# A change to a kernel

A Trainium2 kernel in raw Bass. Each change is traced through the code before it is run; then its result is given, and at the end why.

## The inputs

From the reference program:

~~~python
D_MODEL = 1024
BATCH = 1
SEQ = 256
DEPTH = 2
DEC_BATCH = 8
DEC_SEQ = 1
PAST_LEN = 1024
PAGE_SIZE = 128
N_EVEN = (DEPTH + 1) // 2
N_ODD = DEPTH // 2
H_A = 8
HD_A = 64
GDN_CONV = 4
GDN_CHUNK = 64
H_B = 8
DK_B = 64
DV_B = 64
HGRN_CHUNK = 32
H_C = 8
HD_C = 64
MOBA_BLOCK = 256
MOBA_TOPK = 3
MOBA_QBLOCK = 64
N_BUCKETS = 32
MAX_DISTANCE = 128
S5_GROUPS = 32
S5_GROUP_CH = 16
S5_STATE = 64
N_MEM = 256
MEM_H = 4
MEM_HD = 128
D_FF = 2816
FFN_CONV = 3
EPS = 1e-6
EV_IN = 4 * H_A * HD_A + 2 * H_A + H_B * (2 * DK_B + 2 * DV_B)
OD_IN = 3 * H_C * HD_C + S5_GROUPS * S5_GROUP_CH
EV_OUT = H_A * HD_A + H_B * DV_B
OD_OUT = H_C * HD_C + S5_GROUPS * S5_GROUP_CH
kernel_name = 'hybrid_gdn_hgrn2_moba_s5_decoder_step'
~~~

The reference program's inputs, by name, type and shape:

~~~text
x_prompt: float32 [1, 256, 1024]
x_sample: float32 [8, 1, 1024]
state_gdn_conv: float32 [1, 8, 3, 1536]
state_gdn: float32 [1, 8, 8, 64, 64]
state_hgrn: float32 [1, 8, 8, 64, 64]
cache_moba_k: float32 [1, 80, 128, 8, 64]
cache_moba_v: float32 [1, 80, 128, 8, 64]
state_s5_re: float32 [1, 8, 32, 64]
state_s5_im: float32 [1, 8, 32, 64]
cache_mem_k: float32 [2, 8, 256, 4, 128]
cache_mem_v: float32 [2, 8, 256, 4, 128]
state_ffn_conv: float32 [2, 8, 2, 2816]
page_table: int32 [8, 8]
mem_prompt: float32 [1, 256, 1024]
rel_bias: float32 [32, 8]
hgrn_lb_raw: float32 [3, 512]
norm_mix: float32 [2, 1024]
norm_mem: float32 [2, 1024]
norm_memkv: float32 [2, 1024]
norm_ffn: float32 [2, 1024]
mem_wq: float32 [2, 1024, 512]
mem_wkv: float32 [2, 1024, 1024]
mem_gq: float32 [2, 128]
mem_gk: float32 [2, 128]
mem_wo: float32 [2, 512, 1024]
ffn_w_gu: float32 [2, 1024, 5632]
ffn_conv_w: float32 [2, 3, 2816]
ffn_conv_b: float32 [2, 2816]
ffn_w_down: float32 [2, 2816, 1024]
ev_w_in: float32 [1, 1024, 4112]
ev_w_out: float32 [1, 1024, 1024]
gdn_conv_w: float32 [1, 4, 1536]
gdn_A_log: float32 [1, 8]
gdn_dt_bias: float32 [1, 8]
gdn_norm: float32 [1, 64]
hgrn_norm: float32 [1, 64]
od_w_in: float32 [1, 1024, 2048]
od_w_out: float32 [1, 1024, 1024]
moba_gq: float32 [1, 64]
moba_gk: float32 [1, 64]
s5_A_re: float32 [1, 32, 64]
s5_A_im: float32 [1, 32, 64]
s5_log_dt: float32 [1, 32]
s5_B_re: float32 [1, 32, 64, 16]
s5_B_im: float32 [1, 32, 64, 16]
s5_C_re: float32 [1, 32, 16, 64]
s5_C_im: float32 [1, 32, 16, 64]
s5_D: float32 [1, 32, 16]
s5_glu_w: float32 [1, 512, 1024]
~~~

## The kernel

This version passes the check below. Parts that the changes do not touch are left out, as marked.

~~~python
import math
from contextlib import ExitStack
import numpy as np
import concourse.bass as bass
from concourse import mybir
F32 = mybir.dt.float32
I32 = mybir.dt.int32
R32 = mybir.dt.float32r
ALU = mybir.AluOpType
ACT = mybir.ActivationFunctionType
AX = mybir.AxisListType.X
D = 1024
KC = D // 128
L = 256
NS = 8
T = L + NS
H = 8
HC = 4
HD = 64
CHK = 128
NCH = L // CHK
HCK = 32
MH = 4
NM = 256
DFF = 2816
FT = DFF // 128
PAGES = 8
POOL_PAGES = 80
NT = 16
LS = L // 2
EPS = 1e-6
BIG = -1.0e30
LEV = 6
HB = CHK // 2
SLOTS = 4
SLOTW = FT * 128
# ... lines 37 to 39 left out
VEC = {}
# ... lines 41 to 45 left out
    VEC[_name] = _off
    _off += _w
VECW = _off
CON = {}
_off = 0
# ... lines 51 to 57 stand in the diff
def constants():
    c = np.zeros((128, CONW), np.float32)
    p = np.arange(128)
    def put(name, a):
        c[:a.shape[0], CON[name]:CON[name] + a.shape[1]] = a
# ... lines 63 to 74 left out
    for h in range(H):
        c[h, CON["selh"] + 128 * h:CON["selh"] + 128 * (h + 1)] = 1.0
        at = CON["selc"] + 64 * h
# ... lines 78 to 82 left out
    for j in range(512):
        dist = j - 255
        c[32 if dist < 0 else bucket(dist), CON["hotx"] + j] = 1.0
    for k in range(1024):
        c[bucket(1024 - k), CON["hots"] + k] = 1.0
# ... lines 88 to 95 stand in the diff
    def lin(name, tiles, per_slot, cols, first=0, after=None):
        for m in range(first, tiles):
# ... lines 98 to 104 left out
    def stream(name, i, cols, last):
        if last is None:
            used[0] += 1
            last = ("used", used[0])
        slots.append(("w" if name[0] == "c" else "page", name, i, cols, last))
        slot_of[(name, i)] = len(slots) - 1
# ... lines 111 to 130 left out
    def attend(name, n, between):
        for i in range(n + 2):
            if i < n:
                order.append(("S", name, i))
            between(i, 0)
            if 0 <= i - 1 < n:
                order.append(("PT", name, i - 1))
            between(i, 1)
            if 0 <= i - 2 < n:
                order.append(("O", name, i - 2))
# ... lines 141 to 198 left out
    def key_pages(i):
        for n in (2 * i, 2 * i + 1):
            stream("pk", n, 2048, ("sc", "moba", n // 4) if n % 4 == 3 else None)
        if n % 4 == 3:
            order.append(("sc", "moba", n // 4))
    def inputs(m):
        if m == 0:
            order.append(("ss", "mix", 1))
        if m == 2:
# ... lines 208 to 215 stand in the diff
        if part:
# ... lines 217 to 242 stand in the diff
    order.append(("ss", "memkv", 1))
# ... lines 244 to 247 left out
def build(nc, A):
    order, slots, slot_of = make_plan()
# ... lines 250 to 259 left out
    for s, (kind, _, _, _, _) in enumerate(slots):
        seen[s % SLOTS] += 16 * (4 if kind == "page" else 1)
        slot_value.append(seen[s % SLOTS])
    with ExitStack() as ctx:
# ... lines 264 to 272 left out
        def bank(key):
            return banks[no[key] % NBANK]
        def blocks(key, n=4, p0=0, p1=128):
            return bank(key)[p0:p1, 0:n * 128].rearrange("p (n k) -> p n k", n=n)
        con = sb("con", [128, CONW])
        vec = sb("vec", [128, VECW])
        pages = sb("pages_sb", [1, NS * PAGES], I32)
        ring, ring_r = split_sb("ring", [128, SLOTS, SLOTW])
# ... lines 281 to 283 left out
        mix, mix_r = split_sb("mix", [128, KC, T])
# ... lines 285 to 296 left out
        relb = sb("relb", [64, H])
# ... lines 298 to 301 left out
        WORK = 22600
        work, work_r = split_sb("work", [128, WORK])
        def place(at, *dims, of=None):
            n = int(np.prod(dims))
            assert at + n <= WORK, (at, n)
            v = (work if of is None else of)[:, at:at + n]
            if len(dims) == 2:
                v = v.rearrange("p (a b) -> p a b", a=dims[0])
            if len(dims) == 3:
                v = v.rearrange("p (a b c) -> p a b c", a=dims[0], b=dims[1])
            if len(dims) == 4:
                v = v.rearrange("p (a b c d) -> p a b c d", a=dims[0], b=dims[1], c=dims[2])
            return v, at + n
        def cst(name, w=128, i=0, p=128):
            return con[0:p, CON[name] + i * w:CON[name] + (i + 1) * w]
# ... lines 317 to 320 left out
        ident, ones, bd = cst("ident"), cst("ones"), cst("bd")
# ... lines 322 to 352 left out
        mx_ready, pp_ready, sel_ready, qz_ready, qz_clear = [
            sem(n) for n in ("mx_ready", "pp_ready", "sel_ready", "qz_ready", "qz_clear")]
# ... lines 355 to 358 left out
        bx_stored, qk_ready, s5h_in = sem("bx_stored"), sem("qk_ready"), sem("s5h_in")
        s5_par, s5_turned, s5_g, s5_end, s5_prod, s5_hs, s5_mats = [
            sem(n) for n in ("s5_par", "s5_turned", "s5_g", "s5_end", "s5_prod", "s5_hs", "s5_mats")]
        eps_ready, relb_ready, s5_gl2 = [sem(n) for n in ("eps_ready", "relb_ready", "s5_gl2")]
# ... lines 363 to 365 left out
        def full(eng, key):
            eng.wait_ge(psum_full, no[key] + 1)
        def drained(eng, key):
            eng.wait_ge(psum_free[no[key] % NBANK], no[key] // NBANK + 1)
        def drain(ins, key):
            return ins.then_inc(psum_free[no[key] % NBANK], 1)
# ... lines 372 to 380 left out
        hnorms = [n for n in norms if n[0] != "ffn"]
# ... lines 382 to 389 stand in the diff
        kb, e = place(e, HC, T)
# ... lines 391 to 397 left out
        ws1, _ = place(e - 2048, HC, NS, HD)
        gs, _ = place(e, 5, T)
        xx, _ = place(e, 4, 256)
# ... lines 401 to 406 left out
        zg, _ = place(WORK - HC * T, HC, T)
        mt, e2 = place(0, 4, 256)
        moff, _ = place(e2, 4, 256)
        sgs, _ = place(0, HC, NS, HD)
# ... lines 411 to 414 left out
        KB, BK, QE, VB, KE, QKD, XX = [3204 + 12 * T + n for n in (0, 4 * T, 8 * T, 12 * T, 16 * T, 16 * T + 3072,
                                                                   16 * T + 5120)]
        zq, _ = place(KB, HC, T)
        zh, _ = place(BK, HC, T)
        zi, _ = place(QE, HC, T)
        zf, _ = place(KE, HC, T)
# ... lines 421 to 423 left out
        lf, _ = place(VB, HC, L)
        bcs, _ = place(2048, HC, L)
# ... lines 426 to 432 left out
        hws2, _ = place(3204, HC, NS, HD)
# ... lines 434 to 436 left out
        hvt, _ = place(XX, NCH, 512)
        hws1, _ = place(XX, HC, NS, HD)
        shs, _ = place(0, HC, NS, HD)
        mh, _ = place(XX + 2048, KC, NM)
# ... lines 441 to 454 left out
        act_, _ = place(0, FT, T)
# ... lines 456 to 467 left out
        zo, e = place(0, 16, T)
        hank, e = place(e, H, 384)
        ovt, e = place(e, 2, 512)
# ... lines 471 to 481 stand in the diff
        s5ab, e = place(e, 2, 4, 128)
        s5ca, e = place(e, 3, NT, 32)
# ... lines 484 to 489 left out
        xs, e2 = place(s0, 2, 2, 2, LS)
        xt5, e2 = place(e2, 2, 2, 2, LS)
        ta, e2 = place(e2, 2, 2, 2, LS)
# ... lines 493 to 515 stand in the diff
        bxs = mixf[0:8, 0:512]
# ... lines 517 to 520 left out
        def _(sp):
            early = CON["neg"]
            sp.dma_start(vec[:, :], A["vec"]).then_inc(vec_in, 16)
            sp.dma_start(x[:, 0:4, :], A["x"][:, 0:4, :]).then_inc(x_in, 16)
            sp.dma_start(x[:, 4:KC, :], A["x"][:, 4:KC, :]).then_inc(x2_in, 16)
            sp.dma_start(con[:, 0:early], A["con"][:, 0:early]).then_inc(con_in, 16)
            for s, (kind, name, i, w, _) in s_slots:
                if s == SLOTS:
                    sp.dma_start(con[:, early:], A["con"][:, early:]).then_inc(con2_in, 16)
                    sp.dma_start(pages[:, :], A["pages"]).then_inc(pages_in, 16)
# ... lines 531 to 553 left out
        def _(pool):
# ... lines 555 to 628 left out
            def ffn_rows(l):
                full(pool, ("lin", f"wo{l}", KC - 1))
                nc.gpsimd.memset(gb[:, :, 0:2], 0.0).then_inc(fpads, 1)
                pool.dma_start(fh, A["fh"][l]).then_inc(fh_in, 16)
                pool.wait_ge(fh_in, 16 * (l + 1))
                for i in range(FT + 2):
# ... lines 635 to 638 left out
                    if i >= 2:
                        pool.wait_ge(ah_ready, l * FT + i - 1)
                        nc.gpsimd.tensor_tensor(act_lo[:, i - 2, :], act_[:, i - 2, :],
                                                act_hi[:, i - 2, :].bitcast(F32), ALU.subtract).then_inc(al_ready, 1)
# ... lines 643 to 646 left out
            ffn_rows(0)
# ... lines 648 to 659 stand in the diff
            store(A["o_v"], zo[:, 8:12, :], kv_stored)
            for i in range(NT // 2):
                pool.wait_ge(s5_g, 4 * (i + 1))
                nc.gpsimd.tensor_copy(hl[:, :, 2 * i:2 * i + 2],
                                      gg[:, i % 2, :, :, LS - 1].rearrange("p n q -> p q n")).then_inc(s5_end, 1)
# ... lines 665 to 670 left out
            for s_, n in ((stored, stores[0]), (hg_stored, 2), (mem_stored, 4), (ffn_stored, 2), (kv_stored, 2)):
                pool.wait_ge(s_, 16 * n)
        @block.scalar
        def _(act):
# ... lines 675 to 680 left out
            def f(out, in_, func, **k):
                if func in (ACT.Ln, ACT.Exp):
                    log_exp_tables()
                elif func not in (ACT.Copy, ACT.Square, ACT.Identity):
                    table[0] = ""
                return nc.scalar.activation(out, in_, func, **k)
# ... lines 687 to 715 left out
            def hn_roots(name, i, w, mean):
                first = hn_no[(name, 0)] + i
# ... lines 718 to 720 left out
                if first:
                    act.wait_ge(hr_ready, first)
                for m in range(2):
                    key = ("hn", name, i + m)
                    drain(f(lnb[:, m, 0:w], bank(key)[:, 0:w], ACT.Ln, scale=mean, bias=epsc), key)
                for m in range(2):
# ... lines 727 to 730 left out
                    f(hr[:, j % 2, 0:w], lnb[:, m, 0:w], ACT.Exp, scale=-0.5).then_inc(hr_ready, 1)
# ... lines 732 to 740 left out
                        hn_roots(name, i - 2, w, mean)
# ... lines 742 to 757 stand in the diff
                        head_exp(name, i)
                    if 0 <= i - 1 < n:
                        head_turned(name, i - 1)
                    if 0 <= i - 2 < n:
                        head_out(name, i - 2, hd)
                    if after:
                        after(i)
            def head_exp(name, i):
                pbuf, _ = att_buf[name]
# ... lines 767 to 769 left out
                for qt in range(2):
                    v = pbuf[:, i % 2, qt * L:(qt + 1) * L]
                    ins = f(v, v, ACT.Exp, bias=smx[:, b, 0, qt:qt + 1], scale=1.0,
                            accum_out=smx[:, b, 1, qt:qt + 1])
                ins.then_inc(p_exp, 1)
            def head_turned(name, i):
                _, ptb = att_buf[name]
# ... lines 777 to 997 left out
            def head_rows(i):
                drained(act, ("lin", "od_in", i))
                return zo[:, i, :]
            def meanwhile(i):
                if i == 2:
                    copy_out(("bx",), bxs, bank(("bx",))[0:8, 0:512])
                    for j in range(2):
                        copy_out(("bs", j), bsp[:, j, :], bank(("bs", j))[:, :])
            headnorm("moba", 8, T, 1.0 / HD, head_rows, meanwhile)
            bx = A["bias_x"]
            act.wait_ge(bx_stored, 16)
# ... lines 1009 to 1039 stand in the diff
                if i >= 2:
                    act.wait_ge(s5_turned, i - 1)
                for m in range(2):
                    key = ("s5x", 2 * i + m)
                    full(act, key)
                    b = bank(key)
                    f(xs[:, i % 2, m].rearrange("p q t -> p (q t)"), b[:, 0:L], ACT.Copy)
# ... lines 1047 to 1058 stand in the diff
                f(ygl[:, c, :], tmpy[:, c, :], ACT.Gelu_apprx_tanh).then_inc(s5_gl2, 1)
            drained(act, ("sx", "moba"))
# ... lines 1061 to 1071 left out
        def _(pe):
            at = [0]
            def begin(key):
                assert order[at[0]] == key, (order[at[0]], key)
                if at[0] >= NBANK:
                    pe.wait_ge(psum_free[at[0] % NBANK], at[0] // NBANK)
                return bank(key)
            def end(ins):
                ins.then_inc(psum_full, 1)
                at[0] += 1
            def mm(out, lhsT, rhs, start=True, stop=True):
                return nc.tensor.matmul(out, lhsT, rhs, start=start, stop=stop, skip_group_check=True)
            def tr(out, in_):
                return nc.tensor.transpose(out, in_, ident)
# ... lines 1086 to 1160 left out
            def attend(name, n, hd, q, k, vt, between):
                for i in range(n + 2):
                    if i < n:
                        head_scores(name, i, hd, q, k)
                    between(i, 0)
                    if 0 <= i - 1 < n:
                        head_turn(name, i - 1)
                    between(i, 1)
                    if 0 <= i - 2 < n:
                        head_values(name, i - 2, hd, vt)
# ... lines 1171 to 1515 left out
            def key_pages(i):
# ... lines 1517 to 1522 left out
                for c in range(HC):
                    for n in pair:
                        s_, j = 4 * (n // 8) + n % 4, n % 4
# ... lines 1526 to 1529 left out
            for m in range(16):
# ... lines 1531 to 1533 left out
                if m == 2:
                    b = begin(("bx",))
                    pe.wait_ge(relb_ready, 2)
                    end(mm(b[0:8, :], relb[0:33, :], cst("hotx", 512, p=33)))
                    for i in range(2):
                        b = begin(("bs", i))
                        o = CON["hots"] + 512 * i
# ... lines 1541 to 1548 stand in the diff
                transposes(("vt", t), [zo[:, 8 + c, t * 128:(t + 1) * 128] for c in range(HC)])
# ... lines 1550 to 1552 left out
            def s5_matrices():
                pe.wait_ge(s5_mats, 1)
                for q in range(2):
                    transposes(("s5ab", q), [tb5[:, q, 4 * c:4 * c + 4, :].rearrange("p n k -> p (n k)") for c in range(4)])
# ... lines 1557 to 1564 stand in the diff
                    drained(pe, ("lin", "od_in", 12 + c))
# ... lines 1566 to 1574 left out
            def pages(i, part):
                if part:
                    return
                if i == 0:
                    b = begin(("self",))
                    pe.wait_ge(qk_ready, 1)
                    for g in range(2):
                        for c in range(HC):
# ... lines 1583 to 1606 stand in the diff
                b = open_(key) if i % 2 == 0 else bank(key)
                if i == 0:
                    pe.wait_ge(s5_hs, 2)
# ... lines 1610 to 1616 stand in the diff
                terms = ((0, 0, 0), (1, 1, 1), (2, 1, 0), (2, 0, 1))
                for w, f_, q in terms:
                    for n in tiles:
# ... lines 1620 to 1626 stand in the diff
                    ins = mm(o(n, L, T), s5c[:, 1, n, :], hsS[:, 1, n, :], False, True)
                if i % 2:
                    close(ins, key)
            def x_pair(i):
                c, pair = i // 2, (2 * i, 2 * i + 1)
                b = [open_(("s5x", n)) for n in pair]
                for q in range(2):
                    for w, f_ in ((s5ab, 0), (s5b, 1)):
                        for m, n in enumerate(pair):
                            js = slice(32 * (n % 4), 32 * (n % 4) + 32)
                            ins = mm(b[m][:, q * LS:(q + 1) * LS], w[js, q, c, :], zo[js, 12 + c, f_:L:2],
# ... lines 1638 to 1647 stand in the diff
                r = [slot("pv", n + m) for m in range(2)]
                for g in range(4):
# ... lines 1650 to 1663 stand in the diff
                drained(pe, ("so", "moba", i))
            pe.wait_ge(sel_ready, SELN["moba"])
            for p in range(2):
                ps = slice(64 * p, 64 * p + 64)
                for c in range(HC):
                    for g in range(2):
# ... lines 1670 to 1677 stand in the diff
            for j in range(H):
                drained(pe, ("O", "moba", j))
            drained(pe, ("sx", "moba"))
# ... lines 1681 to 1694 left out
        def _(dve):
            step = Steps(dve, dve_step)
            V = nc.vector
            def tt(out, a, b, op):
                return V.tensor_tensor(out, a, b, op)
            def stt(out, a, s, b, op0, op1):
                return V.scalar_tensor_tensor(out, a, s, b, op0, op1)
# ... lines 1702 to 1783 left out
            def attend(name, n, hd, scale, after):
                scores, normalise = head_steps(name, hd, scale)
                for i in range(n + 1):
                    if i < n:
                        scores(i)
                    if i >= 1:
                        normalise(i - 1)
                    after(i)
# ... lines 1792 to 1801 left out
            step(V.tensor_copy(relb[0:32, :], cols("relb", H, 0, 0, 32)))
# ... lines 1803 to 1867 left out
                    step(V.tensor_tensor_scan(gs[0:8, 4, ts], cst("ones", p=8), gs[0:8, 1, ts], 0.0, ALU.mult, ALU.add))
# ... lines 1869 to 2108 left out
                    ins = V.tensor_scalar(msel[:, g, :], cst("sel", 4 * MH), msm[:, g, 3:4], None, ALU.mult)
                ins.then_inc(sel_ready, 1)
                full(dve, ("sx", name))
                drain(V.tensor_copy(mix[:, 0:4, L:T], bank(("sx", name))[:, 0:32].rearrange("p (h s) -> p h s", h=MH)),
                      ("sx", name))
# ... lines 2114 to 2176 left out
            dve.wait_ge(r_ready, norms.index(("mix", 1)) + 1)
            def od_in(m):
                key = ("lin", "od_in", m)
# ... lines 2180 to 2188 stand in the diff
            step(ms(sinT[:, :, 0:1], 0.0))
# ... lines 2190 to 2221 left out
            od_in(5)
# ... lines 2223 to 2236 stand in the diff
            qk_norm((4, 5))
            od_in(10)
# ... lines 2239 to 2241 left out
            dve.wait_ge(qz_ready, QZN["moba"] + 1)
# ... lines 2243 to 2246 left out
            for m in range(8, 12):
                drained(dve, ("lin", "od_in", m))
            V.tensor_copy(vs, zo[:, 8:12, L:T])
            for i in range(2):
# ... lines 2251 to 2257 stand in the diff
                    step(tt(w1_, a, cb(ca), ALU.mult))
                    step(tt(w2_, b, cb(cb_), ALU.mult))
                    return tt(out, w1_, w2_, op)
# ... lines 2261 to 2274 stand in the diff
            def sample_states():
                dve.wait_ge(s5h_in, 16)
# ... lines 2277 to 2296 left out
            def own_score():
                full(dve, ("self",))
                drain(V.tensor_scalar(gs2[:, 2, :], bank(("self",))[:, 0:2], HD ** -0.5, col("relb0"), ALU.mult, ALU.add),
                      ("self",))
            def score_rows(k):
                g, half = k // 2, k % 2
                key = ("sc", "moba", k)
                full(dve, key)
                dst = ssc[:, g, 512 * half:512 * half + 512]
                V.tensor_reduce(gsm[:, 0, 4 * g + 2 * half:4 * g + 2 * half + 2],
# ... lines 2307 to 2370 stand in the diff
                halves = bank(key)[:, 0:L].rearrange("p (f k) -> p k f", f=2)
                pairs = lambda v: v.rearrange("p (k f) -> p k f", f=2)
                stt(pairs(tmpy[:, c, 0:L]), pairs(zo[:, 12 + c, 0:L]), col("s5_d", c), halves, ALU.mult, ALU.add)
                drain(stt(tmpy[:, c, L:T], zo[:, 12 + c, L:T], col("s5_d", c), bank(key)[:, L:T], ALU.mult, ALU.add),
# ... lines 2375 to 2387 stand in the diff
                    drained(dve, ("s5x", n))
                tt(ta[:, b], xs[:, b], tab(cosT, i), ALU.mult)
                if i == 0:
                    full(dve, ("O", "moba", H - 1))
                tt(tb, xt5[:, b], tab(sinT, i), ALU.mult).then_inc(s5_turned, 1)
# ... lines 2393 to 2406 left out
            y_out(3)
# ... lines 2408 to 2416 stand in the diff
            step(tt(t16[:, 0, :], hl[:, 0, :], cl, ALU.mult))
# ... lines 2418 to 2429 left out
            for c in range(HC):
# ... lines 2431 to 2433 left out
                drain(tt(mix[:, 4 + c, :], bank(key)[:, 0:T], tmp[:, c % 2, :], ALU.mult), key)
# ... lines 2435 to 2443 left out
def stream(w, per):
    k, m = w.shape
    a = w.reshape(k // 128, 128, m // 128, 128).transpose(2, 1, 0, 3)
    a = a.reshape(m // 128 // per, per, 128, k // 128, 128).transpose(0, 2, 1, 3, 4)
    return np.ascontiguousarray(a.reshape(m // 128 // per, 128, -1))
def layout(i):
# ... lines 2450 to 2453 left out
    vec = np.zeros((128, VECW), np.float32)
    def put(name, v, at=0):
        v = np.asarray(v)
        vec[:v.shape[0], VEC[name] + at:VEC[name] + at + v.shape[1]] = v
# ... lines 2458 to 2469 left out
    put("s5_dt", np.repeat(g["s5_log_dt"][0], 64).reshape(NT, 128).T)
    put("s5_d", g["s5_D"][0].reshape(4, 128).T)
# ... lines 2472 to 2479 stand in the diff
        vec[:, VEC["w_ab"] + 40 * k:VEC["w_ab"] + 40 * k + 8] = w[128 * k:128 * k + 128, z:z + 8]
        vec[:, VEC["w_ab"] + 40 * k + 32:VEC["w_ab"] + 40 * k + 40] = w[128 * k:128 * k + 128, z + 8:z + 16]
# ... lines 2482 to 2524 left out
def kernel(**inputs):
# ... lines 2526 to 2528 left out
    arrays, A = {}, {}
    for name, a in layout(inputs).items():
        arrays[f"in_{name}"] = a
        A[name] = nc.dram_tensor(f"in_{name}", a.shape, mybir.dt.from_np(a.dtype), kind="ExternalInput").ap()
    for name, shape in _OUT.items():
        A[name] = nc.dram_tensor(f"out_{name}", shape, F32, kind="ExternalOutput").ap()
    A["bias_x"] = nc.dram_tensor("bias_x", (8, 512), F32, kind="Internal").ap()
# ... lines 2536 to 2556 left out
    return tuple(np.ascontiguousarray(a) for a in out)
~~~

## The check

Each version is built for the chip and then run in the instruction-level simulator with its race detector on. The run must end, and the outputs must be finite and agree with the reference within bounds. A version can fail by a data race, a semaphore race, a deadlock, NaN or inf, wrong values, a read of memory that it has not written, or a refusal by the build. The simulator fills memory that was never written with NaN and refuses most reads of bytes that still belong to an earlier tile.

## Change 1, to the kernel above

~~~diff
--- before.py
+++ after.py
@@ -51,7 +51,7 @@
 for _name, _w in [("ident", 128), ("ones", 128), ("bd", 128), ("neg", 128), ("i2", 64), ("lev", LEV * 64),
                   ("levt", LEV * 64),
                   ("selh", H * 128), ("selc", HC * 128), ("hotx", 512), ("hots", 1024),
-                  ("cmask", 128), ("sel", 4 * H)]:
+                  ("cmask", 128), ("sel", 4 * H), ("psel", 4 * H), ("own", 4), ("off", 4)]:
     CON[_name] = _off
     _off += _w
 CONW = _off
@@ -88,8 +88,13 @@
     for q in range(H):
         for j in range(4):
             c[32 * j + q, CON["sel"] + 4 * q + j] = 1.0
+            for b in range(4):
+                c[32 * j + 8 * b + q, CON["psel"] + 4 * q + j] = 1.0
+    put("own", (p[:, None] // 8 % 4 == np.arange(4)[None]) * 1.0)
+    put("off", np.where(p[:, None] // 8 % 4 == np.arange(4)[None], 0.0, BIG))
     put("cmask", ((p[:, None] // HCK == p[None] // HCK) & (p[None] >= p[:, None])) * 1.0)
     return c
+TURN_AT = (1, 2, 4, 5)
 def make_plan():
     order, slots, slot_of = [], [], {}
     used = [0]
@@ -208,8 +213,8 @@
             order.extend([("bx",), ("bs", 0), ("bs", 1)])
         if 2 <= m < 10:
             order.append(("hn", "moba", m - 2))
-        if m >= 9 and m % 2:
-            key_pages((m - 9) // 2)
+        if m >= 7 and m % 2:
+            key_pages((m - 7) // 2)
     lin("od_in", 16, 2, 2048, after=inputs)
     order.extend([("vt", 0), ("vt", 1)])
     def pages(i, part):
@@ -217,26 +222,31 @@
             return
         if i == 0:
             order.append(("self",))
-        if i < 4:
-            key_pages(4 + i)
         if i == 4:
             order.extend([("s5ab", 0), ("s5ab", 1), ("s5k",)])
-        if i == 5:
+        if i == 1:
             order.extend([("s5s", j) for j in range(4)])
-        if i == 7:
-            order.extend([("pt", "moba", j) for j in range(4)])
+        if i in TURN_AT:
+            order.append(("pt", "moba", TURN_AT.index(i)))
         if i == 8:
             order.extend([("s5x", 0), ("s5x", 1)])
+        if i < 3:
+            key_pages(5 + i)
+        elif i < 9:
+            value_pages(i - 3)
+    def value_pages(i):
+        for m in (2 * i, 2 * i + 1):
+            stream("pv", m, 2048, ("so", "moba", m // 4) if m % 4 == 3 else None)
+        if i % 2:
+            order.append(("so", "moba", i // 2))
     attend("moba", H, pages)
-    for n in range(0, NT, 2):
-        for m in (n, n + 1):
-            stream("pv", m, 2048, ("so", "moba", m // 4) if m % 4 == 3 else None)
-        if m % 4 == 3:
-            order.append(("so", "moba", m // 4))
-        if n + 2 < NT:
-            order.extend([("s5x", n + 2), ("s5x", n + 3)])
-        if n % 4 == 0 and n:
-            order.append(("s5y", n // 4 - 1))
+    for i in range(NT // 2):
+        if i + 1 < NT // 2:
+            order.extend([("s5x", 2 * i + 2), ("s5x", 2 * i + 3)])
+        if i < 2:
+            value_pages(i + 6)
+        if i % 2 == 0 and i:
+            order.append(("s5y", i // 2 - 1))
     order.extend([("s5y", 3), ("sx", "moba")])
     lin("glu", 8, 4, 2048)
     lin("od_out", 4, 2, 2048)
@@ -382,8 +392,8 @@
         square_of = lambda m: (hsq[:, 0, :], hsq[:, 1, :], tmp[:, 0, :], tmp[:, 1, :])[(m - 1) % 3 + 1 if m else 0]
         NORM_G = {"mix": "norm_mix", "memkv": "norm_memkv", "mem": "norm_mem", "ffn": "norm_ffn"}
         G4 = [(t, p) for t in range(NCH) for p in range(2)]
-        MXN = {"mem0": 0, "moba": 2, "mem1": 3}
-        QZN = {"mem0": 0, "moba": 1, "mem1": 3}
+        MXN = {"mem0": 0, "moba": 2, "mem1": 7}
+        QZN = {"mem0": 0, "moba": 1, "mem1": 2}
         SELN = {"mem0": 1, "moba": 2, "mem1": 3}
         zqkv, e = place(0, 12, 3 + T)
         qkv, e = place(e, 12, T)
@@ -471,11 +481,11 @@
         osb, e = place(e, 2, 512)
         opt, e = place(e, 2, 512)
         att_buf["moba"] = (osb, opt)
+        bsp_at = e
         bsp, e = place(e, 2, 512)
-        spt, _ = place(e - 1024, 4, 4, 4, H)
+        spt = [place(e + 512 * k, 4, 4, 32)[0] for k in range(4)]
         ssc, e = place(e, 2, 1024)
         kz, _ = place(e - 1024, HC, NS, 32)
-        ssc_at = e - 2048
         cosT, e = place(e, NT, LS)
         sinT, e = place(e, NT, LS)
         s5bt, e = place(e, 2, NT, 32)
@@ -493,23 +503,25 @@
         tb, e2 = place(e2, 2, 2, LS)
         gg, e2 = place(e2, 2, 2, 2, LS)
         first, e2 = place(e2, 2, 2, 2, LS)
-        assert e2 <= ssc_at - 1024
-        PP = [first] + [place(ssc_at + 1024 * i, 2, 2, 2, LS)[0] for i in range(2)]
+        assert e2 + 512 <= bsp_at
         oTf = oT[:, :, :].rearrange(flat)
+        halves_of = lambda v: [v[:, 0], v[:, 1]]
+        PP = [halves_of(first), halves_of(place(bsp_at, 2, 2, 2, LS)[0]),
+              [place(e2, 2, 2, LS)[0], oTf[:, 512:1024].rearrange("p (n q t) -> p n q t", n=2, q=2)]]
         hsS = oTf[:, 0:256].rearrange("p (q n s) -> p q n s", q=2, n=NT)
         w3, w4 = [oTf[:, o:o + 128].rearrange("p (n s) -> p n s", n=NT) for o in (256, 384)]
         mixf, tmpf = mix[:, :, :].rearrange(flat), tmp[:, :, :].rearrange("p a b -> p (a b)")
         qz = mixf[:, 1056:2080].rearrange("p (c s h) -> p c s h", c=HC, s=NS)
         osm = mixf[:, 1056:2080].rearrange("p (g n) -> p g n", g=2)
         relr = tmpf[0:32, 0:128]
-        sel2 = tmpf[:, 128:256].rearrange("p (a g n) -> p a g n", a=2, g=2)
+        sel2 = tmpf[:, 64:256].rearrange("p (a g n) -> p a g n", a=3, g=2)
         gsm = tmpf[:, 256:256 + 72].rearrange("p (r n) -> p r n", r=9)
         gs2 = tmpf[:, 336:336 + 20].rearrange("p (r g) -> p r g", g=2)
         sqf, hf_ = sq[:, :, :].rearrange(flat), h[:, :, :].rearrange(flat)
         s5b = sqf[:, 0:1024].rearrange("p (q c n) -> p q c n", q=2, c=4)
         s5c = sqf[:, 1024:2048].rearrange("p (q n k) -> p q n k", q=2, n=NT)
-        s5cp = hf_[:, 0:1536].rearrange("p (q n k) -> p q n k", q=3, n=NT)
-        s5h = hf_[:, 1536:1792].rearrange("p (q n s) -> p q n s", q=2, n=NT)
+        s5cp = [ring[:, q, 2048:2560].rearrange("p (n k) -> p n k", n=NT) for q in range(3)]
+        s5h = ring[:, 3, 2048:2304].rearrange("p (q n s) -> p q n s", q=2, n=NT)
         s5o = sb("s5o", [128, 2, NT, 9])
         hl = sb("hl", [128, 2, NT])
         t16 = sb("t16", [128, 4, NT])
@@ -648,12 +660,11 @@
             full(pool, ("ss", "mix", 1))
             pool.dma_start(s5b, A["s5b"]).then_inc(s5_in, 16)
             pool.dma_start(s5c, A["s5c"]).then_inc(s5_in, 16)
+            pool.dma_start(s5h, A["s5h"]).then_inc(s5h_in, 16)
             pool.wait_ge(ffn_stored, 16)
             pool.dma_start(s5bt, A["s5bt"]).then_inc(s5_in, 16)
             drained(pool, ("bx",))
             pool.dma_start(A["bias_x"], bxs).then_inc(bx_stored, 16)
-            full(pool, ("lin", "od_in", 15))
-            pool.dma_start(s5h, A["s5h"]).then_inc(s5h_in, 16)
             pool.wait_ge(hn_done, hn_no[("moba", 7)] + 1)
             store(A["o_k"], zo[:, 4:8, :], kv_stored)
             drained(pool, ("lin", "od_in", 11))
@@ -742,16 +753,11 @@
             def copy_out(key, dst, src):
                 full(act, key)
                 drain(f(dst, src, ACT.Copy), key)
-            def samples_out(dst, meanwhile):
-                act.wait_ge(qz_ready, QZN["moba"] + 2)
-                for i in range(4):
-                    meanwhile(i)
-                    key = ("so", "moba", i)
-                    full(act, key)
-                    for s_ in (2 * i, 2 * i + 1):
-                        r = 32 * (s_ % 4)
-                        ins = f(dst[r:r + H, s_ // 4, :], bank(key)[r:r + H, :], ACT.Copy)
-                    drain(ins, key)
+            def samples_out(dst, i):
+                key = ("so", "moba", i)
+                full(act, key)
+                r = 64 * (i % 2)
+                drain(f(dst[r:r + 64, i // 2, :], bank(key)[r:r + 64, :], ACT.Copy), key)
             def attend(name, n, hd, after=None):
                 for i in range(n + 2):
                     if i < n:
@@ -1009,31 +1015,36 @@
             act.wait_ge(hn_done, hn_no[("moba", 4)] + 1)
             act.dma_start(hank, bass.AP(tensor=bx.tensor, offset=bx.offset,
                                         ap=[[1, 128], [512, H], [1, 384]])).then_inc(bias_in, 16)
+            def page_weights(k):
+                g, half = k // 2, k % 2
+                act.wait_ge(mx_ready, MXN["moba"] + k + 1)
+                for b in (2 * half, 2 * half + 1):
+                    v = ssc[:, g, 256 * b:256 * (b + 1)]
+                    ins = f(v, v, ACT.Exp, bias=gsm[:, 5, 4 * g + b:4 * g + b + 1], scale=1.0,
+                            accum_out=gsm[:, 6, 4 * g + b:4 * g + b + 1])
+                ins.then_inc(pp_ready, 1)
+            def block_weights():
+                act.wait_ge(mx_ready, MXN["moba"] + 5)
+                f(gs2[:, 4:6, :], gs2[:, 4:6, :], ACT.Exp).then_inc(pp_ready, 1)
+            def turned(k):
+                copy_out(("pt", "moba", k), spt[k].rearrange("p n j r -> p (n j r)"), bank(("pt", "moba", k))[:, :])
+            page_weights(0)
+            page_weights(1)
             for t in range(2):
                 copy_out(("vt", t), ovt[:, t, :], bank(("vt", t))[:, :])
-            def page_weights():
-                act.wait_ge(mx_ready, MXN["moba"] + 1)
-                for g in range(2):
-                    for b in range(4):
-                        v = ssc[:, g, 256 * b:256 * (b + 1)]
-                        ins = f(v, v, ACT.Exp, bias=gsm[:, 5, 4 * g + b:4 * g + b + 1], scale=1.0,
-                                accum_out=gsm[:, 6, 4 * g + b:4 * g + b + 1])
-                        if b % 2:
-                            ins.then_inc(pp_ready, 1)
-                    f(gs2[:, 4, g:g + 1], gs2[:, 2, g:g + 1], ACT.Exp, bias=gs2[:, 3, g:g + 1], scale=1.0)
-                ins = f(gs2[:, 9, 0:1], gs2[:, 2, 0:1], ACT.Copy)
-                ins.then_inc(pp_ready, 1)
             def beside_heads(i):
+                if i in TURN_AT:
+                    turned(TURN_AT.index(i))
+                if i in (2, 4):
+                    page_weights(i // 2 + 1)
+                if i == 6:
+                    block_weights()
+                if i in (4, 6, 8):
+                    samples_out(osm, i // 2 - 2)
                 if i == 4:
                     for q in range(2):
                         copy_out(("s5ab", q), s5ab[:, q].rearrange("p c n -> p (c n)"), bank(("s5ab", q))[:, :])
                     copy_out(("s5k",), s5k.rearrange("p c n -> p (c n)"), bank(("s5k",))[:, 0:128])
-                if i == 5:
-                    page_weights()
-                if i == 7:
-                    for j in range(4):
-                        key = ("pt", "moba", j)
-                        copy_out(key, spt[:, j], bank(key)[:, :].rearrange("p (n j h) -> p n j h", n=4, j=4)[:, :, :, 0:H])
                 if i == 8:
                     inputs_out(0)
             def inputs_out(i):
@@ -1047,12 +1058,11 @@
                     f(xt5[:, i % 2, m, 0, :], b[:, LS:L], ACT.Copy)
                     drain(f(xt5[:, i % 2, m, 1, :], b[:, 0:LS], ACT.Copy, scale=-1.0), key)
             attend("moba", H, 64, beside_heads)
-            inputs_out(1)
-            def meanwhile(i):
-                if i:
-                    inputs_out(2 * i)
-                    inputs_out(2 * i + 1)
-            samples_out(osm, meanwhile)
+            for i in range(NT // 2):
+                if i == 2:
+                    samples_out(osm, 3)
+                if i + 1 < NT // 2:
+                    inputs_out(i + 1)
             act.wait_ge(kv_stored, 32)
             for c in range(HC):
                 drained(act, ("s5y", c))
@@ -1541,8 +1551,8 @@
                         end(mm(b[:, :], relr, con[0:32, o:o + 512]))
                 if 2 <= m < 10:
                     hn("moba", m - 2, T, bd)
-                if m >= 9 and m % 2:
-                    key_pages((m - 9) // 2)
+                if m >= 7 and m % 2:
+                    key_pages((m - 7) // 2)
             for m in range(8, 12):
                 drained(pe, ("lin", "od_in", m))
             for t in range(2):
@@ -1557,8 +1567,8 @@
                 b = begin(("s5k",))
                 for n in range(NT):
                     o = b[32 * (n % 4):32 * (n % 4) + 32, 32 * (n // 4):32 * (n // 4) + 32]
-                    mm(o, s5bt[:, 0, n, :], s5cp[:, 0, n, :], True, False)
-                    ins = mm(o, s5bt[:, 1, n, :], s5cp[:, 2, n, :], False, True)
+                    mm(o, s5bt[:, 0, n, :], s5cp[0][:, n, :], True, False)
+                    ins = mm(o, s5bt[:, 1, n, :], s5cp[2][:, n, :], False, True)
                 end(ins)
             def sample_inputs():
                 for c in range(HC):
@@ -1583,24 +1593,26 @@
                             ins = mm(b[:, g:g + 1], kz[:, c, 4 * g:4 * g + 4, :].rearrange("p s h -> p (s h)"),
                                      ones[:, 0:1], c == 0, c == HC - 1)
                     end(ins)
-                if i < 4:
-                    key_pages(4 + i)
                 if i == 4:
                     s5_matrices()
-                if i == 5:
+                if i == 1:
                     sample_inputs()
-                if i == 7:
-                    for k in range(4):
-                        b = begin(("pt", "moba", k))
-                        pe.wait_ge(pp_ready, k + 1)
-                        for n in range(4):
-                            ins = tr(b[:, 128 * n:128 * n + 128],
-                                     ssc[:, k // 2, 512 * (k % 2) + 128 * n:512 * (k % 2) + 128 * n + 128])
-                        end(ins)
+                if i in TURN_AT:
+                    k = TURN_AT.index(i)
+                    b = begin(("pt", "moba", k))
+                    pe.wait_ge(pp_ready, k + 1)
+                    for n in range(4):
+                        ins = tr(b[:, 128 * n:128 * n + 128],
+                                 ssc[:, k // 2, 512 * (k % 2) + 128 * n:512 * (k % 2) + 128 * n + 128])
+                    end(ins)
                 if i == 8:
                     for q in range(2):
                         drained(pe, ("s5ab", q))
                     x_pair(0)
+                if i < 3:
+                    key_pages(5 + i)
+                elif i < 9:
+                    value_pages(i - 3)
             def y_pair(i):
                 c, tiles = i // 2, (2 * i, 2 * i + 1)
                 key = ("s5y", c)
@@ -1610,7 +1622,7 @@
                     drained(pe, ("s5k",))
                 pe.wait_ge(s5_prod, i + 1)
                 o = lambda n, lo, hi: b[32 * (n % 4):32 * (n % 4) + 32, lo:hi]
-                p = lambda n, f, q: PP[i % 3][:, f, n % 2, q, :]
+                p = lambda n, f, q: PP[i % 3][f][:, n % 2, q, :]
                 for n in tiles:
                     js = slice(32 * (n % 4), 32 * (n % 4) + 32)
                     mm(o(n, 0, LS), s5k[js, c, :], zo[js, 12 + c, 0:L:2], True, False)
@@ -1620,7 +1632,7 @@
                         mm(o(n, 1, LS), s5ca[:, w, n, :], p(n, f_, q)[:, 0:LS - 1], False, w == 2 and q == 1)
                 for w, f_, q in terms:
                     for n in tiles:
-                        mm(o(n, LS, L), s5cp[:, w, n, :], p(n, f_, q), w == 0, w == 2 and q == 1)
+                        mm(o(n, LS, L), s5cp[w][:, n, :], p(n, f_, q), w == 0, w == 2 and q == 1)
                 for n in tiles:
                     mm(o(n, L, T), s5c[:, 0, n, :], hsS[:, 0, n, :], True, False)
                 for n in tiles:
@@ -1638,10 +1650,11 @@
                                      f_ == 0, f_ == 1)
                             if q == 1 and f_ == 1:
                                 close(ins, ("s5x", n))
-            attend("moba", H, 64, zo[:, 0:4, :], zo[:, 4:8, :], ovt, pages)
-            for i in range(4):
-                drained(pe, ("pt", "moba", i))
-            for n in range(0, NT, 2):
+            def value_pages(i):
+                if i % 4 == 0:
+                    for j in (i // 2, i // 2 + 1):
+                        drained(pe, ("pt", "moba", j))
+                n = 2 * i
                 key = ("so", "moba", n // 4)
                 b = open_(key) if n % 4 == 0 else bank(key)
                 half = n // 2 % 2
@@ -1650,14 +1663,18 @@
                     for m in range(2):
                         s_ = 2 * (n // 4) + m
                         j = s_ % 4
-                        ins = mm(b[32 * j:32 * j + H, :], spt[:, 2 * (s_ // 4) + half, g, j, :],
+                        ins = mm(b[32 * j:32 * j + 32, :], spt[2 * (s_ // 4) + half][:, g, j, :],
                                  r[m][:, 512 * g:512 * g + 512], half == 0 and g == 0, half == 1 and g == 3)
                         if g == 3:
                             slot_done(ins, "pv", n + m)
-                if n + 2 < NT:
-                    x_pair(n // 2 + 1)
-                if n:
-                    y_pair(n // 2 - 1)
+            attend("moba", H, 64, zo[:, 0:4, :], zo[:, 4:8, :], ovt, pages)
+            for i in range(NT // 2):
+                if i + 1 < NT // 2:
+                    x_pair(i + 1)
+                if i < 2:
+                    value_pages(i + 6)
+                if i:
+                    y_pair(i - 1)
             y_pair(NT // 2 - 1)
             b = begin(("sx", "moba"))
             for i in range(4):
@@ -1670,8 +1687,9 @@
                         hh_ = 2 * c + p
                         mm(b[ps, 8 * c + 4 * g:8 * c + 4 * g + 4], osm[:, g, 64 * hh_:64 * hh_ + 64],
                            sel2[:, 0, g, 4 * hh_:4 * hh_ + 4])
-                ins = mm(b[ps, 32:64], ones[:, 0:64],
-                         sel2[:, 1].rearrange("p g (c b j) -> p b c g j", c=HC, b=2)[:, p])
+                for a in (1, 2):
+                    ins = mm(b[ps, 32 * a:32 * a + 32], ones[:, 0:64],
+                             sel2[:, a].rearrange("p g (c b j) -> p b c g j", c=HC, b=2)[:, p])
             end(ins)
             for m in range(8):
                 lin("glu", m, HC, 4, ygl, T, lambda k: pe.wait_ge(s5_gl2, k + 1))
@@ -2180,9 +2198,8 @@
                 full(dve, key)
                 drain(tt(zo[:, m, :], bank(key)[:, 0:T], rs[:, :], ALU.mult), key)
             od_in(0)
-            step(V.memset(relr, 0.0))
-            V.tensor_copy(relr.rearrange("p (j h) -> p j h", j=4)[:, :, 0:H],
-                          relb[0:32, :].unsqueeze(1).broadcast_to([32, 4, H])).then_inc(relb_ready, 1)
+            V.tensor_copy(relr.rearrange("p (j h) -> p j h", j=16),
+                          relb[0:32, :].unsqueeze(1).broadcast_to([32, 16, H])).then_inc(relb_ready, 1)
             ms = lambda v, c_: V.memset(v, c_)
             dve.wait_ge(ffn_stored, 16)
             ms(cosT[:, :, 0:1], 1.0)
@@ -2223,14 +2240,15 @@
             turn_tables(32)
             od_in(6)
             qk_norm((2, 3))
-            od_in(7)
             step(ms(qz, 0.0))
             dve.wait_ge(hn_done, hn_no[("moba", 3)] + 1)
             for c in range(HC):
                 for p in range(2):
                     ps = slice(64 * p, 64 * p + 64)
-                    ins = V.tensor_copy(qz[ps, c, :, 2 * c + p], zo[ps, c, L:T])
+                    ins = V.tensor_copy(qz[ps, c].rearrange("p s (b h) -> p s b h", b=4)[:, :, :, 2 * c + p],
+                                        zo[ps, c, L:T].unsqueeze(2).broadcast_to([64, NS, 4]))
             ins.then_inc(qz_ready, 1)
+            od_in(7)
             od_in(8)
             turn_tables(64)
             od_in(9)
@@ -2251,7 +2269,6 @@
                 drained(dve, ("bs", i))
             def s5_output_matrices(part):
                 dve.wait_ge(s5_in, 48)
-                full(dve, ("lin", "od_in", 15))
                 cb = lambda v: v.unsqueeze(2).broadcast_to([128, NT, 32])
                 w1_, w2_ = [s5ab[:, i].rearrange("p c (n k) -> p (c n) k", k=32) for i in range(2)]
                 def turned(out, a, b, ca, cb_, op):
@@ -2261,14 +2278,14 @@
                 def minus(out, v):
                     step(V.tensor_scalar(out, v, -1.0, None, ALU.mult))
                 if part == 0:
-                    step(turned(s5cp[:, 0], s5c[:, 0], s5c[:, 1], cr, ci, ALU.subtract))
-                    step(turned(s5cp[:, 1], s5c[:, 0], s5c[:, 1], ci, cr, ALU.add))
-                    minus(s5cp[:, 2], s5cp[:, 1])
-                    minus(s5cp[:, 1], s5cp[:, 0])
+                    step(turned(s5cp[0], s5c[:, 0], s5c[:, 1], cr, ci, ALU.subtract))
+                    step(turned(s5cp[1], s5c[:, 0], s5c[:, 1], ci, cr, ALU.add))
+                    minus(s5cp[2], s5cp[1])
+                    minus(s5cp[1], s5cp[0])
                     minus(s5c[:, 1], s5c[:, 1])
                     return
-                step(turned(s5ca[:, 0], s5cp[:, 0], s5cp[:, 2], ar, ai, ALU.add))
-                step(turned(s5ca[:, 2], s5cp[:, 2], s5cp[:, 0], ar, ai, ALU.subtract))
+                step(turned(s5ca[:, 0], s5cp[0], s5cp[2], ar, ai, ALU.add))
+                step(turned(s5ca[:, 2], s5cp[2], s5cp[0], ar, ai, ALU.subtract))
                 minus(s5ca[:, 1], s5ca[:, 0])
                 step(turned(tb5[:, 0], s5bt[:, 0], s5bt[:, 1], ar, ai, ALU.subtract))
                 turned(tb5[:, 1], s5bt[:, 1], s5bt[:, 0], ar, ai, ALU.add).then_inc(s5_mats, 1)
@@ -2307,64 +2324,64 @@
                                 bank(key)[:, :].rearrange("p (b t) -> p b t", b=2), AX, ALU.add)
                 drain(stt(dst, bank(key)[:, :], HD ** -0.5, bsp[:, half, :], ALU.mult, ALU.add), key)
                 drained(dve, key)
-                step(V.tensor_reduce(gsm[:, 1, 4 * g + 2 * half:4 * g + 2 * half + 2],
-                                     dst.rearrange("p (b t) -> p b t", b=2), AX, ALU.max))
+                at = 4 * g + 2 * half
+                step(V.tensor_reduce(gsm[:, 1, at:at + 2], dst.rearrange("p (b t) -> p b t", b=2), AX, ALU.max))
+                stt(gsm[:, 5, at:at + 2], gsm[:, 1, at:at + 2], -1.0, cst("off", 4)[:, 2 * half:2 * half + 2],
+                    ALU.mult, ALU.add).then_inc(mx_ready, 1)
             gv = gsm[:, 0, :].rearrange("p (g b) -> p g b", g=2)
-            cnt = gsm[:, 2, :].rearrange("p (g b) -> p g b", g=2)
-            cmp_ = gs2[:, 0, :]
+            beats = tmpf[:, 436:460].rearrange("p (g b n) -> p g b n", g=2, b=4)
             def choose_pages():
-                for b in range(4):
-                    first = True
-                    for b2 in range(4):
-                        if b2 == b:
-                            continue
-                        op = ALU.is_ge if b2 < b else ALU.is_gt
-                        if first:
-                            step(tt(cnt[:, :, b], gv[:, :, b2], gv[:, :, b], op))
-                        else:
-                            step(tt(cmp_, gv[:, :, b2], gv[:, :, b], op))
-                            step(tt(cnt[:, :, b], cnt[:, :, b], cmp_, ALU.add))
-                        first = False
+                for d in range(1, 4):
+                    low, high = gv[:, :, 0:4 - d], gv[:, :, d:4]
+                    tt(beats[:, :, d:4, 3 - d], low, high, ALU.is_ge)
+                    ins = tt(beats[:, :, 0:4 - d, d - 1], high, low, ALU.is_gt)
+                step(ins)
+                step(V.tensor_reduce(gsm[:, 2, :], beats.rearrange("p g b n -> p (g b) n"), AX, ALU.add))
                 step(V.tensor_scalar(gsm[:, 3, :], gsm[:, 2, :], 3.0, BIG, ALU.is_ge, ALU.mult))
                 step(tt(gsm[:, 4, :], gsm[:, 1, :], gsm[:, 3, :], ALU.add))
                 step(V.tensor_reduce(gs2[:, 1, :], gsm[:, 4, :].rearrange("p (g b) -> p g b", g=2), AX, ALU.max))
-                step(tt(gs2[:, 5, :], gs2[:, 1, :], gs2[:, 2, :], ALU.max))
-                step(V.tensor_scalar(gs2[:, 3, :], gs2[:, 5, :], -1.0, None, ALU.mult))
+                step(tt(gs2[:, 3, :], gs2[:, 1, :], gs2[:, 2, :], ALU.max))
+                both = lambda r: gsm[:, r, :].rearrange("p (g b) -> p g b", g=2)
+                step(tt(both(7), both(4), cst("own", 4).unsqueeze(1).broadcast_to([128, 2, 4]), ALU.mult))
+                step(V.tensor_reduce(gs2[:, 0, :], both(7), AX, ALU.add))
+                step(tt(gs2[:, 4, :], gs2[:, 0, :], gs2[:, 3, :], ALU.subtract))
+                tt(gs2[:, 5, :], gs2[:, 2, :], gs2[:, 3, :], ALU.subtract).then_inc(mx_ready, 1)
+            def weigh_blocks():
+                dve.wait_ge(pp_ready, 5)
+                step(V.tensor_reduce(gs2[:, 6, :], gsm[:, 6, :].rearrange("p (g b) -> p g b", g=2), AX, ALU.add))
+                step(tt(gs2[:, 7, :], gs2[:, 6, :], gs2[:, 4, :], ALU.mult))
                 for g in range(2):
-                    ins = V.tensor_scalar(gsm[:, 5, 4 * g:4 * g + 4], gsm[:, 3, 4 * g:4 * g + 4], gs2[:, 3, g:g + 1], None,
-                                          ALU.add)
-                ins.then_inc(mx_ready, 1)
-                V.memset(osm, 0.0).then_inc(qz_ready, 1)
+                    V.tensor_scalar(sel2[:, 0, g, :], cst("psel", 4 * H), gs2[:, 4, g:g + 1], None, ALU.mult)
+                    ins = V.tensor_scalar(sel2[:, 1, g, :], cst("psel", 4 * H), gs2[:, 5, g:g + 1], 0.25,
+                                          ALU.mult, ALU.mult)
+                step(ins)
+                for g in range(2):
+                    ins = stt(sel2[:, 2, g, :], cst("psel", 4 * H), gs2[:, 7, g:g + 1], sel2[:, 1, g, :],
+                              ALU.mult, ALU.add)
+                ins.then_inc(sel_ready, 1)
             def beside_heads(i):
                 if i == 0:
                     own_score()
-                    s5_output_matrices(0)
                 if i == 1:
-                    s5_output_matrices(1)
-                if i == 2:
+                    sample_states()
+                if i == 1:
                     score_rows(2)
-                if i == 4:
+                if i == 3:
                     score_rows(3)
+                if i == 5:
                     choose_pages()
-                if i == 5:
-                    sample_states()
+                if i == 7:
+                    weigh_blocks()
+            score_rows(0)
             od_in(12)
-            score_rows(0)
+            s5_output_matrices(0)
             od_in(13)
+            score_rows(1)
             od_in(14)
+            s5_output_matrices(1)
             od_in(15)
-            score_rows(1)
             dve.wait_ge(bias_in, 16)
             attend("moba", H, 64, HD ** -0.5, beside_heads)
-            dve.wait_ge(pp_ready, 5)
-            step(V.tensor_reduce(gs2[:, 6, :], gsm[:, 6, :].rearrange("p (g b) -> p g b", g=2), AX, ALU.add))
-            step(tt(gs2[:, 7, :], gs2[:, 6, :], gs2[:, 4, :], ALU.add))
-            step(V.reciprocal(gs2[:, 8, :], gs2[:, 7, :]))
-            for g in range(2):
-                ins = V.tensor_scalar(sel2[:, 0, g, :], cst("sel", 4 * H), gs2[:, 8, g:g + 1], None, ALU.mult)
-                ins = V.tensor_scalar(sel2[:, 1, g, :], cst("sel", 4 * H), gs2[:, 8, g:g + 1], gs2[:, 4, g:g + 1],
-                                      ALU.mult, ALU.mult)
-            ins.then_inc(sel_ready, 1)
             def y_out(c):
                 key = ("s5y", c)
                 full(dve, key)
@@ -2375,13 +2392,11 @@
                       key)
             tab = lambda v, i: v[:, 2 * i:2 * i + 2, :].unsqueeze(2).broadcast_to([128, 2, 2, LS])
             def products(i):
-                if i == 1:
-                    full(dve, ("pt", "moba", 3))
                 if i >= 3:
                     full(dve, ("s5y", (i - 3) // 2))
                 dve.wait_ge(s5_g, 4 * (i + 1))
-                tt(PP[i % 3][:, 0], gg[:, i % 2], tab(cosT, i), ALU.mult)
-                tt(PP[i % 3][:, 1], gg[:, i % 2], tab(sinT, i), ALU.mult).then_inc(s5_prod, 1)
+                tt(PP[i % 3][0], gg[:, i % 2], tab(cosT, i), ALU.mult)
+                tt(PP[i % 3][1], gg[:, i % 2], tab(sinT, i), ALU.mult).then_inc(s5_prod, 1)
             for i in range(NT // 2):
                 b = i % 2
                 for n in (2 * i, 2 * i + 1):
@@ -2408,9 +2423,12 @@
             full(dve, ("sx", "moba"))
             w = tmpf[:, 360:392].rearrange("p (c s) -> p c s", c=HC)
             b = bank(("sx", "moba"))
-            ob, pb = [b[:, 32 * i:32 * i + 32].rearrange("p (c s) -> p c s", c=HC) for i in range(2)]
+            share = tmpf[:, 464:496].rearrange("p (c s) -> p c s", c=HC)
+            ob, pb, total = [b[:, 32 * i:32 * i + 32].rearrange("p (c s) -> p c s", c=HC) for i in range(3)]
+            step(V.reciprocal(share, total))
             step(tt(w, vs, pb, ALU.mult))
-            drain(tt(mix[:, 0:4, L:T], w, ob, ALU.add), ("sx", "moba"))
+            step(tt(w, w, ob, ALU.add))
+            drain(tt(mix[:, 0:4, L:T], w, share, ALU.mult), ("sx", "moba"))
             drained(dve, ("sx", "moba"))
             dve.wait_ge(s5_end, NT // 2)
             cl, sl = cosT[:, :, LS - 1], sinT[:, :, LS - 1]
@@ -2472,8 +2490,8 @@
     vec[32:40, VEC["small"]] = g["gdn_dt_bias"][0]
     vec[0:8, VEC["small"] + 1] = g["gdn_A_log"][0]
     put("relb", g["rel_bias"])
-    for j in range(4):
-        vec[32 * j:32 * j + H, VEC["relb0"]] = g["rel_bias"][0]
+    for j in range(16):
+        vec[8 * j:8 * j + H, VEC["relb0"]] = g["rel_bias"][0]
     w = g["ev_w_in"][0]
     z = 4 * 512
     for k in range(KC):
~~~

### Trace

1. Inventory, in diff order.
 - Constants `psel`, `own`, `off` are added.
 - Plan: `TURN_AT`; key pages start at m=7; value pages move into the attention loop.
 - `MXN`/`QZN` totals change.
 - `spt` now overlays `ssc`; `PP` moves to `bsp`, the `opt` tail and `oTf[512:1024]`; `sel2` widens to columns 64:256.
 - `s5cp`/`s5h` move from `h` to ring columns 2048 and up; the `s5h` DMA is issued earlier.
 - ACT: `samples_out` per index, `page_weights(k)`, `block_weights`, `turned`.
 - PE: order, 32-row value matmuls, a third `sx` column group.
 - DVE: replicated `relr`/`qz`, block mask, `beats`, `weigh_blocks`, final reciprocal.
 - `relb0` is replicated 16 times.

2. Row layout. Does each row carry the right block? `relr` is written as 16×8 = 128 columns, all of them, so the dropped memset leaves no hole. `qz` puts each head at 8b+h for b=0..3. Partition 32j+8b+q then holds all scores of sample j, head q. `off` is 0 where p//8%4==b and BIG elsewhere; `own` and `psel[32j+8b+q, 4q+j]` use the same index. The layouts agree.

3. Softmax. `gsm[5]` = -max_b + off, so non-own blocks exponentiate to 0. `gs2[6]` is the own sum, `gs2[4]` = exp(own masked max - m), and `gs2[7]` their product. Self is weighted by 0.25 over four copies. `sel2[2]` adds both, so `total` is the denominator. The maximum block or self contributes at least about 1, so the reciprocal is finite. An unselected block gives about -1e30 and then 0; 0 × -1e30 is a signed zero, not NaN.

4. Is every element of `beats` written? d=1 writes b=1..3 at n=2 and b=0..2 at n=0. d=2 writes b=2,3 at n=1 and b=0,1 at n=1. d=3 writes b=3 at n=0 and b=0 at n=2. That is 6+4+2 = 12 of 12 per g. Ties keep `is_ge` for the lower block, as before.

5. Semaphore totals. `mx_ready`: base 2, four from `score_rows`, one from `choose_pages`, giving 7 = `MXN["mem1"]`. `qz_ready` loses the osm memset: 1+1 = 2 = `QZN["mem1"]`. `pp_ready`: 4+1 = 5, as waited in `weigh_blocks`. Each wait names a count reached by one producer in order.

6. Does `spt[k]` overwrite live `ssc`? `e+512*k` is exactly chunk k of `ssc`. PE transposes chunk k, and ACT writes after `full(act, key)`. `page_weights(k)` precedes through `pp_ready`. `kz` lies on `ssc[:,1]`; `score_rows(2)` runs at i=1, after `own_score` waited for `("self",)`. Closed.

7. `osm` aliases `qz`. Its first write is `samples_out(0)`, after `so` 0 is full. PE ran all key pages by i=2 and `so` 0 closes at i=4, and the Trainium skill's TensorE page states that matmuls complete in program order. Copies of rows 0:64 and 64:128 for two groups fill all 128 rows, so the removed memset is covered.

8. PP overlays. Taking `s0` as the start of `hank`, which the assertion fits, `e2+512 <= bsp_at` holds exactly, since 5632+512 = 6144. `bsp` is last read by `score_rows(3)` on DVE itself. The `opt` tail is written at products(2), after `full(dve, ("O","moba",7))`. `oTf[512:1024]` lies beyond `hsS`, `w3` and `w4`; other uses of `oT` are left out. Reuse of PP three trips later keeps its wait on `s5y`.

9. Ring tails. `od_in`, page, `glu` and `od_out` slots write 2048 columns; s5 data sits at 2048:2560. Earlier 2816-wide FFN data is consumed before `full(pool, ("ss","mix",1))`. Later wide slots come after the PE reads in `y_pair`. Removing `full(dve, od_in 15)` matched leaving `h`. `tb5`'s address is on a left-out line.

10. Bank positions, with vt0 = 0: S0 2, self 3, sc2 4, S1 5, s5s 6-9, pt0 10, PT0 11, S2 12, pt1 13, sc3 14, PT1 15, O0 16, S3 17, PT2 18, O1 19, S4 20, s5ab 21-22, s5k 23, pt2 24, so0 25, PT3 26, O2 27, S5 28, pt3 29, so1 33, so2 41, O7 44.
 - sc0 opens at m=7 and needs lin6 drained; DVE does that before `qz_ready`.
 - sc3 opens at i=1 and needs s5s0 (6); `sample_states()` at DVE i=1 drains it, and scores(1) and normalise(0) need nothing from PT0.
 - so0 opens at i=3 and needs S3 (17), drained by scores(3).
 - so1 opens at i=5 and needs so0, drained by ACT i=4. That trip needs O2 (27), already issued.
 - so2 opens at i=7 and needs so1, drained at ACT i=6.
 - so3 opens in the tail and needs so2 (41), drained at ACT i=8.
 - s5y0 (52) needs O7; s5y1 (57) needs so3 (49), drained before inputs_out(3).
 No cycle.

11. Is ACT blocked early? `page_weights(0)` and `(1)` precede the vt copies. They need `score_rows(0)` and `(1)`, which DVE reaches before od_in 14 with no ACT work pending. pt2 at i=4 needs `pp_ready` 3, given at ACT i=2; pt3 at i=5 needs 4, given at ACT i=4. `block_weights` at i=6 needs `choose_pages` at DVE i=5, and `weigh_blocks` at i=7 needs `block_weights`.

12. The qz wait at m=7 needs `hn_done` for row 3. hn 3 is issued at m=5 and qk_norm((2,3)) runs before it on DVE. od_in(7) moving later delays no bank that this chain needs.

13. Operands. `sel2` is 3·2·32 = 192 columns. It meets `relr`, whose PE reads are ordered by the drained `bs`. `share`, 464:496, misses `w` and `beats`. `sx` column groups end at 96. The final DVE operations each take at most one PSUM tensor. Lines placing `vs` are left out. The constants grow by 160 bytes per partition.

14. Weighing. No fault follows from the printed lines. The riskiest new access is the in-place `spt[k]` over `ssc`, closed by `full(act, key)` in `copy_out`. The next is the early bank openings, closed by the drains in step 10. Residual risk sits in left-out aliases such as `tb5`, `oT` and `vs`. The forecast is a pass.

Verdict before the run: it passes the check (chance of passing: 77 in 100).

### Result

The version passed the check. It also gave the right result on a Trainium2 chip.

## Why change 1 passed

A near version deadlocked:

~~~text
DeadlockException: Deadlock detected!
simulate(): machine quiescent with 25 timeline(s) still parked — deadlock:
  core 0 I-12525: parked on SemWait { wait: SyncWait { sync_type: semaphore, id: 100, ant_name: Some("psum_full"), wait_mode: sem_ge_imm, wait_value: Some(345), wait_reg: None }, receive_overhead_ns: 11 }
  core 0 I-13612: parked on SemWait { wait: SyncWait { sync_type: semaphore, id: 129, ant_name: Some("pages_used"), wait_mode: sem_ge_imm, wait_value: Some(18), wait_reg: None }, receive_overhead_ns: 0 }
[cut]
~~~

From that version to this one:

~~~diff
--- before.py
+++ after.py
@@ -1040,6 +1040,6 @@
                 if i == 6:
                     block_weights()
-                if i in (5, 7, 9):
-                    samples_out(osm, (i - 5) // 2)
+                if i in (4, 6, 8):
+                    samples_out(osm, i // 2 - 2)
                 if i == 4:
                     for q in range(2):
~~~

The tightest place is the drain of the value banks on ACT. Counting from `("vt", 0)` as 0, `so` 0 is event 25 and `so` 1 is event 33. They share a bank if `NBANK` is 8; that value is on a left-out line. PE opens `so` 1 in `value_pages(2)` at trip 5, before it issues PT4 (30) and O3 (31), so it needs `so` 0 drained first.

ACT runs `head_exp(i)`, `head_turned(i - 1)`, `head_out(i - 2)` and only then `after(i)`. With `if i in (4, 6, 8):` the drain of `so` 0 follows PT3 (26) and O2 (27), which PE issues before that open.

With `if i in (5, 7, 9):` it stands behind `head_turned(4)`, which needs PT4. PE waits for the drain and ACT for PT4: a cycle. The parked `psum_full` wait for 345 is DVE's wait for S6, which PE issues after that open. The `pages_used` wait for 18 is likely page loading held up behind PE. The message names neither engine.

The rule comes from the code: a bank's drain must not sit behind a result that PE issues only after reopening that bank.

The trace in hindsight. The forecast was right. Step 10 decided it: "so1 opens at i=5 and needs so0, drained by ACT i=4. That trip needs O2 (27), already issued." This is the edge that the near version breaks. Step 14 ranked the overlay of `spt` on `ssc` above it. Steps 8, 9 and 13 leaned on left-out places (`s0`, `oT`, `tb5`, `vs`), and step 9 on unseen ring order. Steps 10 and 11 assumed the bank count, the waits inside the head helpers and ACT's earlier progress. The pass settles these doubts for the checker, and the right result on the chip supports them there.

To carry over. When bank drains move into a software-pipelined loop, number the bank events and check that each drain comes, in its engine's order, before any wait for a result that PE issues after reopening that bank.
